# A change to a kernel

A Trainium2 kernel in raw Bass. Each change is traced through the code before it is run; then its result is given, and at the end why.

## The inputs

From the reference program:

~~~python
D_MODEL = 1024
BATCH = 1
SEQ = 256
DEPTH = 2
DA_HEADS = 4
DA_HEAD_DIM = 64
DA_V_DIM = 2 * DA_HEAD_DIM
ROPE_THETA = 500000.0
ROPE_ROT_DIM = DA_HEAD_DIM // 4
Q_BLOCK = 128
RET_HEADS = 4
RET_QK_DIM = 64
RET_V_DIM = 2 * RET_QK_DIM
RET_CHUNK = 128
RET_ROPE_THETA = 10000.0
DA_Q_W = DA_HEADS * 2 * DA_HEAD_DIM
DA_K_W = DA_HEADS * 2 * DA_HEAD_DIM
DA_V_W = DA_HEADS * DA_V_DIM
RET_Q_W = RET_HEADS * RET_QK_DIM
RET_K_W = RET_HEADS * RET_QK_DIM
RET_V_W = RET_HEADS * RET_V_DIM
RET_G_W = RET_V_W
GATE_W = 2 * D_MODEL
IN_W = DA_Q_W + DA_K_W + DA_V_W + RET_Q_W + RET_K_W + RET_V_W + RET_G_W + GATE_W
D_FF = 2816
N_EXPERTS = 8
TOP_K = 2
N_DENSE = (DEPTH + 1) // 2
N_MOE = DEPTH // 2
EPS = 1e-6
kernel_name = "hybrid_diffattn_retention_gated_moe"
_drawn_inputs = setup_inputs
def setup_inputs(seed: int = 0) -> dict:
    key = jax.random.key(seed)
    ks = jax.random.split(key, 24)
    f32 = jnp.float32
    def nrm(k, shape, fan_in):
        return jax.random.normal(k, shape, f32) * (fan_in ** -0.5)
    def gain(k, shape):
        return 1.0 + 0.05 * jax.random.normal(k, shape, f32)
    x = jax.random.normal(ks[0], (BATCH, SEQ, D_MODEL), f32)
    positions = jnp.broadcast_to(jnp.arange(SEQ, dtype=jnp.int32)[None, :], (BATCH, SEQ))
    return {
        "x": x,
        "positions": positions,
        "attn_norm": gain(ks[1], (DEPTH, D_MODEL)),
        "w_in": nrm(ks[2], (DEPTH, D_MODEL, IN_W), D_MODEL),
        "da_q_norm": gain(ks[3], (DEPTH, DA_HEAD_DIM)),
        "da_k_norm": gain(ks[4], (DEPTH, DA_HEAD_DIM)),
        "lam_q1": 0.1 * jax.random.normal(ks[5], (DEPTH, DA_HEAD_DIM), f32),
        "lam_k1": 0.1 * jax.random.normal(ks[6], (DEPTH, DA_HEAD_DIM), f32),
        "lam_q2": 0.1 * jax.random.normal(ks[7], (DEPTH, DA_HEAD_DIM), f32),
        "lam_k2": 0.1 * jax.random.normal(ks[8], (DEPTH, DA_HEAD_DIM), f32),
        "da_subln": gain(ks[9], (DEPTH, DA_V_DIM)),
        "w_proj_da": nrm(ks[10], (DEPTH, DA_V_W, D_MODEL), DA_V_W),
        "w_proj_ret": nrm(ks[11], (DEPTH, RET_V_W, D_MODEL), RET_V_W),
        "w_out": nrm(ks[12], (DEPTH, D_MODEL, D_MODEL), D_MODEL),
        "ffn_norm": gain(ks[13], (DEPTH, D_MODEL)),
        "dense_w1": nrm(ks[14], (N_DENSE, D_MODEL, D_FF), D_MODEL),
        "dense_w3": nrm(ks[15], (N_DENSE, D_MODEL, D_FF), D_MODEL),
        "dense_w2": nrm(ks[16], (N_DENSE, D_FF, D_MODEL), D_FF),
        "w_router": nrm(ks[17], (N_MOE, D_MODEL, N_EXPERTS), D_MODEL),
        "moe_w1": nrm(ks[18], (N_MOE, N_EXPERTS, D_MODEL, D_FF), D_MODEL),
        "moe_w3": nrm(ks[19], (N_MOE, N_EXPERTS, D_MODEL, D_FF), D_MODEL),
        "moe_w2": nrm(ks[20], (N_MOE, N_EXPERTS, D_FF, D_MODEL), D_FF),
    }
def setup_inputs(seed=0):
    import zlib
    import numpy as np
    out = dict(_drawn_inputs(seed))
    spreads = {}
    factors = {}
    for name, (base, spread) in spreads.items():
        noise = np.random.default_rng([zlib.crc32(name.encode()), seed]).standard_normal(out[name].shape)
        drawn = base * np.exp(spread * noise) if base else spread * noise
        out[name] = __import__('jax').numpy.asarray(drawn.astype(out[name].dtype))
    for name, factor in factors.items():
        out[name] = (out[name] * factor).astype(out[name].dtype)
    return out
~~~

## The kernel

This version passes the check below. Parts that the changes do not touch are left out, as marked.

~~~python
import math
from contextlib import ExitStack
import numpy as np
import concourse.bass as bass
from concourse import mybir
F32 = mybir.dt.float32
F32R = mybir.dt.float32r
I32 = mybir.dt.int32
U32 = mybir.dt.uint32
ALU = mybir.AluOpType
ACT = mybir.ActivationFunctionType
AX = mybir.AxisListType
P = 128
SEQ = 256
TT = SEQ // P
D = 1024
KC = D // P
# ... lines 18 to 23 left out
FF = 2816
FC = FF // P
E = 8
# ... lines 27 to 32 left out
UNIT = 2048
RAW, SPLIT = 6, 3
SLICES = FF // 256
IN_GROUPS = IN_W // 512
MIX_UNITS = 2 * IN_GROUPS + 4 + 4
FFN_UNITS = 2 * SLICES + FC // 2
WIDE = FF // 512
PIECES = WIDE + 1
MIX_BASE = [0, MIX_UNITS + FFN_UNITS]
DENSE_BASE = MIX_UNITS
MOE_BASE = MIX_BASE[1] + MIX_UNITS
OVER_BASE = MOE_BASE + E * FFN_UNITS
FEW = 64
SMALL = (2, 4, 6, 7)
BY_COUNT = {1: 0, 2: 6, 3: 1, 4: 5, 5: 2, 6: 4, 7: 3}
# ... lines 48 to 54 stand in the diff
def moe_orders():
    chain = [load for p in CHAIN for load in loads_of(p)]
    few = [load for p in SMALL for load in loads_of(p)]
    n_chain, n_few = (sum(count for _, _, count in loads) for loads in (chain, few))
    loaded, taken, done, n = [], [], 0, 0
# ... lines 60 to 72 left out
LOADS, TAKEN = moe_orders()
# ... lines 74 to 85 left out
Y_ZERO = E * P
# ... lines 87 to 89 left out
ZQK, ZV, ZR, ZRV, ZG = 0, 2048, 3072, 4096, 5120
SGA, SGB = 6144, 8192
# ... lines 92 to 95 left out
    at, out = 0, {}
# ... lines 97 to 126 left out
def build(nc, x, boot_d, positions, units_d, pairs_d, lasts_d, zeros_d, cols_d, rows_d, out):
    ctx = ExitStack()
    with ctx:
        def sb(name, shape, dt=F32):
            return ctx.enter_context(nc.sbuf_tensor(name, shape, dt))
        def sem(name):
            return ctx.enter_context(nc.semaphore(name))
# ... lines 134 to 146 left out
        sel = over("sel", 2 * TT * P)
        few_at = place[0]
        selT = over("selT", 2 * TT * P)
# ... lines 150 to 156 left out
        few_gT = over("few_gT", FC * FEW)[:, :].rearrange("p (c n) -> p c n", c=FC)
# ... lines 158 to 174 left out
        raw = sb("raw", [P, RAW, UNIT])
        wh_at = (nc.sbuf_base + 31) // 32 * 32
        wh = sb("wh", [P, SPLIT, UNIT], F32R)
        y_back_rows = nc.alloc_sbuf_tensor_at("y_back_rows", [P, D], F32, offset=wh_at)
        wl = sb("wl", [P, SPLIT, UNIT], F32R)
# ... lines 180 to 182 left out
        ys = nc.alloc_sbuf_tensor_at("ys", [P, TT, D], F32, offset=xt_at + 4 * 2 * KC * P)
# ... lines 184 to 191 left out
        y_d = nc.dram_tensor("y_rows", (Y_ZERO + 1, D), F32, kind="Internal").ap()
# ... lines 193 to 196 left out
        ident, mask, iota, before, fold, freq, g_sub, g_qk_t = (
            col(n) for n in ("ident", "mask", "iota", "before", "fold", "freq", "g_sub", "g_qk_t"))
# ... lines 199 to 237 left out
        comb = sb("comb", [P, TT, E])
# ... lines 239 to 252 left out
        ps = ctx.enter_context(nc.psum_tensor("ps", [P, 8, 512], F32))
# ... lines 254 to 263 left out
        lo_ready = sem("lo_ready")
        unit_used = sem("unit_used")
# ... lines 266 to 314 left out
        g_lo = sem("g_lo")
# ... lines 316 to 329 left out
        table_ready = sem("table_ready")
        sel_ready = sem("sel_ready")
        sel_tile = sem("sel_tile")
        gat = sem("gat")
        gat_hi = sem("gat_hi")
# ... lines 335 to 341 stand in the diff
        order_ready = sem("order_ready")
        y_back = [sem(f"y_back{r}") for r in range(4)]
        few_sig = sem("few_sig")
        few_half = sem("few_half")
# ... lines 346 to 348 left out
        few_lo = sem("few_lo")
        few_y = sem("few_y")
        few_sent = sem("few_sent")
# ... lines 352 to 356 left out
        few_sel_cp = sem("few_sel_cp")
        few_sum = [sem(f"few_sum{n}") for n in range(2)]
# ... lines 359 to 363 left out
        h_add = sem("h_add")
# ... lines 365 to 367 left out
        def l_no(p):
            return CHAIN.index(p) if isinstance(p, int) else p - len(SMALL)
# ... lines 370 to 373 left out
        def gate_places(p, s):
            bank = 6 * ((s + turn(p)) % 2)
            if s < WIDE:
                return ps[:, bank, :], ps[:, bank + 1, :], 512, slice(4 * s, 4 * s + 4)
            return ps[:, bank, 0:256], ps[:, bank, 256:512], 256, slice(4 * s, 4 * s + 2)
        def few_places(p, s):
            if s < WIDE:
                return ps[:, 2, 0:256], ps[:, 3, 0:256], 256
            return ps[:, 2, 0:P], ps[:, 2, P:2 * P], P
        def down_banks(p):
# ... lines 384 to 392 stand in the diff
            return few_no(p) * PIECES + s + 1
        def bank_free(p, s):
            return pieces_done(p, s) - 2 if s >= 2 else pieces_done(p, 0) - 1
        def boot(at, width):
            return boot_d[P * at:P * (at + width)].rearrange("(p n) -> p n", p=P)
        class Units:
# ... lines 399 to 405 left out
            def count(self, j):
                n = self.number(j)
                return self.at(used(n) if n < OVER_BASE else n + 1, self.per)
# ... lines 409 to 411 left out
            def splits(self, j):
                return self.at(self.split_no(j) + 1, self.per)
# ... lines 414 to 418 left out
            def split_slot(self, j):
                return self.split_no(j) % SPLIT
            def in_ring(self, j):
                return self.raw_slots == RAW and self.number(j) >= MOE_BASE
            def raw(self, j):
                n = self.number(j)
                if self.in_ring(j):
                    i, half = LOAD_OF[n]
                    return ring[i % RING][:, half * UNIT:(half + 1) * UNIT]
                return raw[:, n % self.raw_slots, :]
# ... lines 429 to 440 left out
        def load_unit(eng, U, j, of):
            m = U.number(j) - U.raw_slots
            if U.i is not None:
                eng.wait_ge(lo_ready, U.splits(j) - U.raw_slots)
            elif m >= 0:
                eng.wait_ge(lo_ready, SPLIT_NO[m] + 1)
            eng.dma_start(U.raw(j), of).then_inc(landed[U.number(j) % U.raw_slots], 16)
        def last_in(slots):
            return max(n for n in range(MOE_BASE) if n % RAW in slots)
        def load_ring(eng, i, e):
            p, j, count = LOADS[i]
            if i >= RING:
                q, first, n = LOADS[i - RING]
                m = NUMBER[q, first + n - 1]
                eng.wait_ge(*((unit_used, used(m)) if is_whole(m) else (lo_ready, SPLIT_NO[m] + 1)))
# ... lines 456 to 459 left out
            else:
                slots = {0: (0, 1), 2: (2, 3), 3: (4, 5)}[i]
                eng.wait_ge(lo_ready, SPLIT_NO[last_in(slots)] + 1)
            to = ring[i % RING]
            if count == 2:
                eng.dma_start(to, pairs_d[e * (FFN_UNITS // 2) + j // 2]).then_inc(loaded[i % RING], 16)
            else:
                eng.dma_start(to[:, 0:UNIT], lasts_d[e]).then_inc(loaded[i % RING], 16)
# ... lines 468 to 474 left out
        def split_hi(act, U, j):
            act.wait_ge(*U.landed(j))
            v = U.slot_free(j)
            if v is not None:
                act.wait_ge(unit_used, v)
            nc.scalar.activation(wh[:, U.split_slot(j), :], U.raw(j), ACT.Copy).then_inc(hi_ready, 1)
# ... lines 481 to 486 left out
        def split_lo(dve, U, j):
            dve.wait_ge(hi_ready, U.splits(j))
            v = U.slot_free(j)
            if v is not None:
                dve.wait_ge(unit_used, v)
            s = U.split_slot(j)
            nc.vector.tensor_tensor(wl[:, s, :], U.raw(j), wh[:, s, :].bitcast(F32),
                                    ALU.subtract).then_inc(lo_ready, 1)
        def product(o, xh, xl, bh, bl, start, stop):
            nc.tensor.matmul(o, xh, bh, start=start, stop=False)
            nc.tensor.matmul(o, xh, bl, start=False, stop=False)
            return nc.tensor.matmul(o, xl, bh, start=False, stop=stop)
# ... lines 499 to 519 left out
        def gemm_unit(pe, U, j, outs, xT, chunks, start, stop, between=None, first_tile=None):
# ... lines 521 to 540 left out
        tok = [slice(t * P, (t + 1) * P) for t in range(TT)]
        gT3 = [g[:, :].rearrange("p (c t n) -> p c t n", c=FC, t=TT) for g in (gT_h, gT_l)]
        moe_gT3 = [g[:, :].rearrange("p (c t n) -> p c t n", c=FC, t=1) for g in (moe_gT_h, moe_gT_l)]
# ... lines 544 to 550 left out
        def _(sp):
# ... lines 552 to 555 left out
            for n, (u, at, width) in enumerate(FIRST_PARTS):
                sp.dma_start(raw[:, u, at:at + width], boot(XT_PARTS[-1] + u * UNIT + at, width)).then_inc(first_part[n], 16)
# ... lines 558 to 586 left out
            with sp.If(n_over > 0):
                sp.wait_ge(unit_used, OVER_BASE)
                with sp.Fori(0, n_over) as k:
                    e = sp.value_load(otab[0:1, bass.ds(k + 8, 1)], min_val=0, max_val=E - 1)
                    U = Units(OVER_BASE, k, FFN_UNITS, SPLIT)
                    for u in range(FFN_UNITS):
                        if u < FFN_UNITS - 1:
                            of = pairs_d[e * (FFN_UNITS // 2) + u // 2][:, (u % 2) * UNIT:(u % 2 + 1) * UNIT]
                        else:
                            of = lasts_d[e]
                        load_unit(sp, U, u, of)
            out_v = out[0].rearrange("(t p) d -> p t d", p=P)
            sp.wait_ge(h_add, n_over * 4 + 6)
            sp.dma_start(out_v[:, :, 0:512], h[:, :, 0:512]).then_inc(stored, 16)
            sp.wait_ge(h_add, n_over * 4 + 7)
            sp.dma_start(out_v[:, 0, 512:D], h[:, 0, 512:D]).then_inc(stored, 16)
            sp.wait_ge(stored, 48)
        @block.gpsimd
        def _(pool):
# ... lines 606 to 610 left out
            def root(to, of):
                n_roots[0] += 1
                pool.wait_ge(ms_ready, n_roots[0])
                nc.gpsimd.tensor_tensor(to, of, nhalf[:, 0:of.shape[-1]], ALU.pow).then_inc(rs_ready, 1)
            for l in range(DEPTH):
# ... lines 616 to 637 left out
                if l == 0:
                    for e in range(1, E):
                        pool.dma_start(y_d[e * P:(e + 1) * P, :], zeros_d).then_inc(y_zero, 16)
            pool.wait_ge(unit_used, MIX_BASE[1] + MIX_UNITS)
            pool.dma_start(y_d[Y_ZERO:Y_ZERO + 1, :], zeros_d[0:1, :]).then_inc(y_sent, 16)
            def rows_in(d, n_rows, e):
                return d[0:n_rows, :].rearrange("(e r) d -> e r d", r=P)[e]
            def store_rows(p, e):
                pool.wait_ge(y_cp, 2 * l_no(p) + 2)
                pool.wait_ge(y_sent, 16 + 16 * l_no(p))
                pool.dma_start(rows_in(y_d, Y_ZERO, e), ys[:, 0, :]).then_inc(y_sent, 16)
            def few_store_rows(p, e):
# ... lines 650 to 658 stand in the diff
                           for p in range(1, E)]
            for p, j in IN_USE:
                if j == FFN_UNITS - 1 and p in CHAIN:
                    store_rows(p, order[p])
                elif j == FFN_UNITS - 1 and p != SMALL[-1]:
                    few_store_rows(p, order[p])
            pool.wait_ge(y_sent, 16 + 16 * len(CHAIN))
            pool.wait_ge(few_sent, 32 * (len(SMALL) - 1))
# ... lines 667 to 673 left out
        def _(act):
# ... lines 675 to 706 left out
            def mixers(l):
                U = Units(MIX_BASE[l])
                gain = g_attn[:, l, :]
                if l == 0:
                    first = mx(ZQK, KC)
# ... lines 712 to 735 left out
                def evac(g):
                    act.wait_ge(unit_used, U.count(2 * g + 1))
                    if g == 0:
                        act.wait_ge(rs_ready, ROOTS * l + 1)
                    for t in range(TT):
                        acc = ps[:, 2 * (g % 2) + t, :]
                        if g < 2:
                            to = mx(ZQK + t * 1024 + g * 512, 512)
                        elif g < 6:
                            to = mx((ZR, ZRV, ZG, ZV)[g - 2] + t * 512, 512)
                        else:
                            to = mx((SGA, SGB)[(g - 6) // 2] + t * 1024 + (g % 2) * 512, 512)
# ... lines 748 to 759 left out
                def exps(k):
                    act.wait_ge(nb_ready, 3 * l + k + 1)
                    for c in range(2):
                        for hd in ((0, 1), (2, 3), (0, 1, 2, 3))[k]:
                            t, n = (1, SEQ) if k < 2 else (0, P)
                            bank = (6, 6, 4)[k] + c
# ... lines 766 to 784 left out
                def yt(r):
                    act.wait_ge(yt_tr, 4 * l + r + 1)
                    c = 2 * (r % 2)
                    to = YR_h[:, c:c + 2].rearrange("p c t n -> p c (t n)") if r < 2 else two_chunks(0, c)
# ... lines 789 to 846 left out
            def h_copy(r):
                act.wait_ge(xt_tr, 8 + r + 1)
                nc.scalar.activation(XT_f[:, 2 * r:2 * r + 2, :], ps[:, 4 + r, :].rearrange("p (a n) -> p a n", a=2),
                                     ACT.Copy).then_inc(xf_act, 1)
            def half_squares(half, tiles=range(TT)):
                to = mx(ZQK, 2048).rearrange("p (t n) -> p t n", t=TT)
# ... lines 853 to 857 left out
            def dense():
                def sigm(j):
                    act.wait_ge(unit_used, Units(DENSE_BASE).count(2 * j + 1))
# ... lines 861 to 898 left out
            for t in range(TT):
                act.wait_ge(logit, t + 1)
                nc.scalar.activation(lgT[:, tok[t]], ps[:, 2 * t, 0:P], ACT.Copy).then_inc(lgt_cp, 1)
            half_squares(1, (1,))
            def gathered_hi(base):
                for n in range(2):
                    act.wait_ge(gat, base + n + 1)
                    nc.scalar.activation(XT_h[:, 4 * n:4 * n + 4, 0], ps[:, 6 + n, :].rearrange("p (c n) -> p c n", c=4),
                                         ACT.Copy).then_inc(gat_hi, 1)
# ... lines 908 to 910 left out
            def few_rows_whole(p):
                for n in range(2):
                    act.wait_ge(few_rows_tr, few_no(p) + n + 1)
                    nc.scalar.activation(few_X[:, 4 * n:4 * n + 4], ps[:, FEW_ROWS[n], :].rearrange("p (c a n) -> p c a n", c=4, a=2),
                                         ACT.Copy).then_inc(few_rows, 1)
            def rows_hi(p, n):
                act.wait_ge(xr_tr, 2 * (l_no(p) - 1) + n + 1)
                nc.scalar.activation(XT_h[:, 4 * n:4 * n + 4, 0],
                                     ps[:, rows_bank(p) + n, :].rearrange("p (c n) -> p c n", c=4),
                                     ACT.Copy).then_inc(xr_hi, 1)
            def sigm(p, U, j0, s):
                z, _, width, _ = gate_places(p, s)
                act.wait_ge(unit_used, U.count(j0 + 4 * s + 1))
                act.wait_ge(g_half, pieces_done(p, s) - 1)
                nc.scalar.activation(moe_sgm[:, 0:width], z, ACT.Sigmoid).then_inc(sig_done, 1)
            def hi(p, s):
                _, _, width, chunks = gate_places(p, s)
                act.wait_ge(g_tr, pieces_done(p, s))
# ... lines 929 to 931 left out
            def few_sigm(p, U, s):
                z, _, width = few_places(p, s)
                act.wait_ge(unit_used, U.count(4 * s + 1))
                if few_done(p, s) > 1:
                    act.wait_ge(few_half, few_done(p, s) - 1)
                nc.scalar.activation(few_sgm[:, 0:width], z, ACT.Sigmoid).then_inc(few_sig, 1)
            def few_copy(p, s):
                act.wait_ge(few_tr, few_done(p, s))
# ... lines 940 to 945 left out
            def few_unit(p, U, j):
# ... lines 947 to 952 left out
                if u == 0:
                    few_sigm(p, U, WIDE)
                    few_copy(p, WIDE - 1)
                if u == 1:
                    few_copy(p, WIDE)
                if u == 8 and few_no(p) % 2 == 1 and few_no(p) + 1 < len(SMALL):
                    few_rows_whole(SMALL[few_no(p) + 1])
                if u == 6 and p == SMALL[-1]:
                    act.wait_ge(few_sel_tr, 1)
                    nc.scalar.activation(selT[:, 0:SEQ], ps[:, TURNED, 0:SEQ], ACT.Copy).then_inc(few_sel_cp, 1)
# ... lines 963 to 972 stand in the diff
                if u < 0 and k == 2:
                    sigm(p, U, 0, s)
                if u < 0 and k == 3 and s >= 1:
                    hi(p, s - 1)
                if u == 0:
                    sigm(p, U, 0, WIDE)
                    hi(p, WIDE - 1)
# ... lines 980 to 985 left out
                if u == 6 and scatter is not None:
                    act.wait_ge(st_tr, scatter)
                    nc.scalar.activation(selT[:, 0:SEQ], ps[:, 6, 0:SEQ], ACT.Copy).then_inc(st_cp, 1)
                then = ahead_of(U, j)
                if then is not None and not (scatter is None and (p, j) == (0, 0)):
                    split_hi(act, *then)
                if u == SLICES - 1:
# ... lines 993 to 999 stand in the diff
            def late_expert(p, U, first, scatter):
                gathered_hi(first)
                for j in range(AHEAD):
                    split_hi(act, U, j)
                for j in range(FFN_UNITS):
                    large_unit(p, U, j, scatter)
# ... lines 1006 to 1019 left out
            act.wait_ge(h_add, n_over * 4 + 8)
            act.dma_start(out[0, P:SEQ, 512:D], h[:, 1, 512:D]).then_inc(stored, 16)
        @block.tensor
        def _(pe):
            def transpose(o, i):
                return nc.tensor.transpose(o, i, ident)
# ... lines 1026 to 1039 left out
            def mixers(l):
# ... lines 1041 to 1058 left out
                def ret_scores(hd):
                    part = slice((hd % 2) * HD, (hd % 2 + 1) * HD)
                    q, k = retT[part, hd // 2], retT[part, 2 + hd // 2]
                    bank = 4 + hd % 2
# ... lines 1063 to 1104 left out
                for n in range(2 * IN_GROUPS):
# ... lines 1106 to 1110 left out
                    outs = [(ps[:, 2 * (g % 2) + t, :], t) for t in range(TT)]
# ... lines 1112 to 1183 left out
                for u in range(4):
# ... lines 1185 to 1187 left out
                    outs = [(ps[:, 2 * n + t, :], t) for t in range(TT)]
# ... lines 1189 to 1191 left out
            def dense():
                U = Units(DENSE_BASE)
                def g_transposes(j):
                    pe.wait_ge(g_ready, j + 1)
                    if j >= 2:
                        pe.wait_ge(g_lo, j - 1)
# ... lines 1198 to 1203 left out
                for j in range(SLICES):
                    if j >= 2:
                        pe.wait_ge(g_ready, j - 1)
                    outs = [(ps[:, 2 * (j % 2) + t, :], t) for t in range(TT)]
# ... lines 1208 to 1217 left out
                for u in range(SLICES - 2):
                    pe.wait_ge(g_lo, u + 1)
# ... lines 1220 to 1222 left out
                pe.wait_ge(g_lo, SLICES)
                pe.wait_ge(lo_ready, U.splits(FFN_UNITS - 1))
                for n in range(2):
                    for u in (SLICES - 2, SLICES - 1):
                        s = U.split_slot(2 * SLICES + u)
                        for a in range(2):
                            b = slice(a * D + n * 512, a * D + (n + 1) * 512)
                            for banks, t in down_outs:
                                last = product(ps[:, banks[n], :], gT3[0][:, 2 * u + a, t], gT3[1][:, 2 * u + a, t],
                                               wh[:, s, b], wl[:, s, b], False, u == SLICES - 1 and a == 1)
                            if n == 1 and u == SLICES - 2 and a == 0:
                                norm_T(2, 0)
                        if n == 1:
# ... lines 1236 to 1254 stand in the diff
                for _ in range(WARM):
                    nc.tensor.matmul(ps[:, 7, 0:P], ones[:, :], ones[:, :], start=True, stop=True)
            warm_up()
            mixers(0)
            dense()
# ... lines 1260 to 1269 left out
            def keep_busy_wide():
                pe.wait_ge(lo_ready, SPLIT_NO[MOE_BASE] + 1)
# ... lines 1272 to 1295 left out
            for t in range(TT):
                pe.wait_ge(lgt_cp, t + 1)
                nc.tensor.matmul(ps[:, 2 * t + 1, 0:E], lgT[:, tok[t]], fold, start=True, stop=True).then_inc(logit, 1)
# ... lines 1299 to 1323 left out
            def gather_rows(p):
                pe.wait_ge(chain_sel, l_no(p))
# ... lines 1326 to 1349 left out
            def g_transposes(p, s):
                width = gate_places(p, s)[2]
                pe.wait_ge(g_ready, pieces_done(p, s))
                pe.wait_ge(g_lo, pieces_done(p, s) - 1)
                for a in range(width // P):
                    last = transpose(ps[:, TURNED, a * P:(a + 1) * P], moe_gbuf[:, a * P:(a + 1) * P])
                last.then_inc(g_tr, 1)
            def scatter(p, b, q, r):
                n, t = divmod(r, 2)
                if r == 0:
                    pe.wait_ge(st_cp, q)
                if t == 0:
                    pe.wait_ge(y_cp, 2 * l_no(p) + n + 1)
# ... lines 1363 to 1384 stand in the diff
                z1, z3, _, _ = gate_places(p, s)
                if k == 0:
                    pe.wait_ge(g_ready, bank_free(p, s))
                if s < WIDE:
                    gemm_unit(pe, U, j0 + j, [((z1, z3)[k // 2], b)], (XT_h, XT_l),
                              range(4 * (k % 2), 4 * (k % 2) + 4), k % 2 == 0, k % 2 == 1)
                else:
                    gemm_unit(pe, U, j0 + j, [(ps[:, 6 * ((s + turn(p)) % 2), :], b)], (XT_h, XT_l),
                              range(4 * k, 4 * k + 4), k == 0, k == 1)
            def large_unit(p, U, j, x_ready, scatter_at=None):
                u = j - 2 * SLICES
                if u < 0:
# ... lines 1397 to 1399 left out
                    if j == 4 and not (isinstance(p, int) and p == 0):
                        pe.wait_ge(y_cp, 2 * l_no(p))
# ... lines 1402 to 1405 left out
                if u == 2 and scatter_at is None and p != CHAIN[-1]:
                    gather_rows(CHAIN[l_no(p) + 1])
                if u == 5 and scatter_at is not None:
                    sel_transposes(p, 0, None)
                if scatter_at is not None and u >= SLICES - 2:
# ... lines 1411 to 1418 stand in the diff
                pe.wait_ge(few_ready, few_done(p, s))
                if few_done(p, s) > 1:
                    pe.wait_ge(few_lo, few_done(p, s) - 1)
                for a in range(few_places(p, s)[2] // P):
                    last = transpose(ps[:, FEW_TURNED, a * P:(a + 1) * P], few_gbuf[:, a * P:(a + 1) * P])
                last.then_inc(few_tr, 1)
            def few_halves(o, x, of, start, stop):
                for half in range(2):
                    at = slice(half * FEW, (half + 1) * FEW)
                    last = nc.tensor.matmul(o[at], x, of[half], start=start, stop=stop, tile_position=(0, half * FEW))
                return last
            def few_gate_unit(p, U, j):
# ... lines 1431 to 1434 left out
                if j == 2 and few_no(p) > 0:
                    pe.wait_ge(few_y, 2 * few_no(p))
                if s > 0 and k == 0:
                    pe.wait_ge(few_half, few_done(p, s - 1))
                if s > 0 and k == 2:
                    pe.wait_ge(few_ready, few_done(p, s - 1))
                pe.wait_ge(*U.landed(j))
                w = U.raw(j).rearrange("p (c n) -> p c n", c=4)
                for a in range(4):
                    c = 4 * (k % 2) + a
                    if s < WIDE:
                        o, of = (z1, z3)[k // 2], [w[:, a, half * width:(half + 1) * width] for half in range(2)]
                    else:
                        o = ps[:, 2, 0:2 * P].rearrange("p (z n) -> p z n", z=2)
                        by_matrix = w[:, a, :].rearrange("p (z h n) -> p z h n", z=2, h=2)
                        of = [by_matrix[:, :, half] for half in range(2)]
                    last = few_halves(o, few_X[:, c, few_no(p) % 2, :], of, c == 0, c == KC - 1)
# ... lines 1452 to 1463 stand in the diff
                u = j - 2 * SLICES
                if u < 0:
                    few_gate_unit(p, U, j)
                    if k == 1 and s >= 1:
                        few_transposes(p, s - 1)
                    return
                few_down_unit(p, U, u)
                if u == 0:
                    few_transposes(p, WIDE)
                if u == 6 and few_no(p) % 2 == 1 and few_no(p) + 1 < len(SMALL):
                    few_gather_rows(SMALL[few_no(p) + 1])
                if u == 5 and p == SMALL[-1]:
                    pe.wait_ge(few_sel, len(SMALL) // 2 + 1)
                    for t in range(TT):
                        last = transpose(ps[:, TURNED, tok[t]], sel[:, t * SEQ:t * SEQ + P])
                    last.then_inc(few_sel_tr, 1)
                if u == SLICES - 1 and p == SMALL[-1]:
                    few_scatter()
# ... lines 1482 to 1493 stand in the diff
                    few_gather_rows(SMALL[0])
                if p in SMALL:
                    few_unit(p, units_of(p), j)
                else:
                    large_unit(p, units_of(p), j, (xr_lo, 2 * l_no(p) - 1) if p else (gat_lo, 1))
# ... lines 1499 to 1501 left out
            with pe.If(n_over > 0):
                with pe.Fori(0, n_over) as k:
                    pe.wait_ge(h_add, k * 4 + 8)
# ... lines 1505 to 1509 left out
        def _(dve):
# ... lines 1511 to 1515 left out
            tt, ts, stt = nc.vector.tensor_tensor, nc.vector.tensor_scalar, nc.vector.scalar_tensor_tensor
# ... lines 1517 to 1576 left out
            def norm_factors(n):
                dve.wait_ge(sq_done, 2 * n + 2)
                ts(ssq[:, 0:TT], ssq[:, 0:TT], 1.0 / D, EPS, ALU.mult, ALU.add).then_inc(ms_ready, 1)
# ... lines 1580 to 1602 left out
            def mixers(l):
                U = Units(MIX_BASE[l])
                gain = g_attn[:, l, :]
                if l == 0:
                    first = mx(ZQK, KC)
# ... lines 1608 to 1629 left out
                def decay_scores(hd):
                    dve.wait_ge(ret_s, 4 * l + hd + 1)
                    bank = 4 + hd % 2
# ... lines 1633 to 1869 left out
            for t in range(TT):
                dve.wait_ge(logit, 3 + t)
                of = ps[:, 2 * t + 1, 0:E]
# ... lines 1873 to 1914 left out
            def expert_order():
# ... lines 1916 to 1919 left out
                key = load[:, 1, 1:E]
# ... lines 1921 to 1995 left out
            def gate(p, s):
                z, _, width, _ = gate_places(p, s)
                dve.wait_ge(sig_done, pieces_done(p, s))
                dve.wait_ge(g_tr, pieces_done(p, s) - 1)
                tt(moe_gbuf[:, 0:width], z, moe_sgm[:, 0:width], ALU.mult).then_inc(g_half, 1)
            def up(p, U, j0, s):
                _, v, width, _ = gate_places(p, s)
                dve.wait_ge(unit_used, U.count(j0 + min(4 * s + 3, 2 * SLICES - 1)))
                dve.wait_ge(g_half, pieces_done(p, s))
                tt(moe_gbuf[:, 0:width], v, moe_gbuf[:, 0:width], ALU.mult).then_inc(g_ready, 1)
            def lo(p, s):
                _, _, width, chunks = gate_places(p, s)
                dve.wait_ge(g_hi, pieces_done(p, s))
                tt(moe_gT3[1][:, chunks, 0], ps[:, TURNED, 0:width].rearrange("p (a n) -> p a n", n=P),
                   moe_gT3[0][:, chunks, 0].bitcast(F32), ALU.subtract).then_inc(g_lo, 1)
            def rows_lo(p, n):
                dve.wait_ge(xr_hi, 2 * (l_no(p) - 1) + n + 1)
                tt(XT_l[:, 4 * n:4 * n + 4, 0], ps[:, rows_bank(p) + n, :].rearrange("p (c n) -> p c n", c=4),
                   XT_h[:, 4 * n:4 * n + 4, 0].bitcast(F32), ALU.subtract).then_inc(xr_lo, 1)
            def add_rows(r):
                t, a = divmod(r, 2)
                dve.wait_ge(y_back[r], 16)
                if a == 1:
                    dve.wait_ge(h_add, r)
                stt(h[:, t, :], back[r][:, 0:D], tw[:, 1 + a, t:t + 1], h[:, t, :], ALU.mult, ALU.add)\
                    .then_inc(h_add, 1)
            def add_back(q, e, r):
                n, t = divmod(r, 2)
                dve.wait_ge(sc_done, q * 4 + (r - 3))
                dve.wait_ge(h_add, q * 4 + 4)
                v = h[:, t, n * 512:(n + 1) * 512]
                stt(v, ps[:, 4 + r, :], comb[:, t, bass.ds(e, 1)], v, ALU.mult, ALU.add).then_inc(h_add, 1)
            def few_gate(p, s):
                z, _, width = few_places(p, s)
                dve.wait_ge(few_sig, few_done(p, s))
                if few_done(p, s) > 1:
                    dve.wait_ge(few_tr, few_done(p, s) - 1)
                tt(few_gbuf[:, 0:width], z, few_sgm[:, 0:width], ALU.mult).then_inc(few_half, 1)
            def few_up(p, U, s):
                _, v, width = few_places(p, s)
                dve.wait_ge(unit_used, U.count(min(4 * s + 3, 2 * SLICES - 1)))
                dve.wait_ge(few_half, few_done(p, s))
                tt(few_gbuf[:, 0:width], v, few_gbuf[:, 0:width], ALU.mult).then_inc(few_ready, 1)
            def few_copy(p, s):
                dve.wait_ge(few_hi, few_done(p, s))
# ... lines 2041 to 2045 left out
                ins.then_inc(few_lo, 1)
            def few_unit(p, U, j):
# ... lines 2048 to 2059 left out
                if u == 1:
                    few_copy(p, WIDE)
                if u == 3 and few_no(p) % 2 == 1 and few_no(p) + 1 < len(SMALL):
                    few_select(SMALL[few_no(p) + 1:few_no(p) + 3])
                if u == 2 and p == SMALL[-1]:
                    few_select_last()
            def few_add(r):
                n, t = divmod(r, 2)
                dve.wait_ge(few_sum[n], t + 1)
                dve.wait_ge(h_add, 4)
                v = h[:, t, n * 512:(n + 1) * 512]
                stt(v, ps[:, FEW_SUMS[r], :], comb[:, t, bass.ds(few_last, 1)], v, ALU.mult, ALU.add).then_inc(h_add, 1)
            def large_unit(p, U, j, scatter_at=None):
                s, k = divmod(j, 4)
                u = j - 2 * SLICES
                first = isinstance(p, int) and p == 0
                if u < 0 and k == 0 and s >= 1:
                    up(p, U, 0, s - 1)
                if u < 0 and k == 2:
                    gate(p, s)
# ... lines 2080 to 2113 left out
            few_last = None
            for p, j in IN_USE:
                if p in SMALL:
                    if (p, j) == (SMALL[-1], 0):
                        dve.wait_ge(order_ready, 1)
                        few_last = dve.value_load(otab[0:1, 1 + BY_COUNT[p]:2 + BY_COUNT[p]], min_val=1, max_val=MIDDLE)
# ... lines 2120 to 2134 left out
def unit_order(inp):
# ... lines 2136 to 2138 left out
    def unit(chunks):
        order.append(np.stack(chunks, 1).reshape(P, 4 * 512))
# ... lines 2141 to 2153 left out
    def ffn(w1, w3, w2, wide):
        w1, w3, w2 = rows_by_chunk(w1), rows_by_chunk(w3), rows_by_chunk(w2)
        for s in range(wide):
            for w in (w1, w3):
                for half in range(2):
                    unit([w[half * 4 + c][:, s * 512:(s + 1) * 512] for c in range(4)])
        for j in range(2 * wide, SLICES):
# ... lines 2161 to 2168 stand in the diff
    for e in range(E):
        ffn(inp["moe_w1"][0][e], inp["moe_w3"][0][e], inp["moe_w2"][0][e], WIDE)
    assert len(order) == OVER_BASE
    return np.stack(order)
def packed(inp):
# ... lines 2174 to 2215 left out
~~~

## The check

Each version is built for the chip and then run in the instruction-level simulator with its race detector on. The run must end, and the outputs must be finite and agree with the reference within bounds. A version can fail by a data race, a semaphore race, a deadlock, NaN or inf, wrong values, a read of memory that it has not written, or a refusal by the build. The simulator fills memory that was never written with NaN and refuses most reads of bytes that still belong to an earlier tile. The race detector takes semaphore waits and drains, with what follows from them, as order. Queue order serves between TensorE's matmuls and transposes, except in the row-tile case below; on another engine it does not order a compute instruction's write after an earlier compute instruction's read, whatever the distance. It also counts as data races, when nothing orders them, two engines on one PSUM bank and 32-partition quadrant, reads included; two matmuls from different row tiles of one tiling mode into one bank and quadrant; and two Pool instructions in which different Q7 cores both read or both write the same 16 partitions, the cores being counted from each operand's start partition. A wait on an engine's compute instruction covers its earlier compute instructions. Most reads of SBUF or PSUM bytes last written under another tensor's name are refused, padding included.

## Change 1, to the kernel above

~~~diff
--- before.py
+++ after.py
@@ -48,7 +48,7 @@
 MIDDLE = E - 1
 LARGE = MIDDLE - len(SMALL)
 CHAIN = tuple(p for p in range(E) if p not in SMALL)
-FEW_FROM, FEW_ALONE = 6, 12
+FEW_FROM, FEW_ALONE = 6, 16
 RING = 5
 def loads_of(p):
     return [(p, j, min(2, FFN_UNITS - j)) for j in range(0, FFN_UNITS, 2)]
@@ -335,7 +335,6 @@
         gat_lo = sem("gat_lo")
         st_tr = sem("st_tr")
         st_cp = sem("st_cp")
-        y_first = sem("y_first")
         y_cp = sem("y_cp")
         y_sent = sem("y_sent")
         yidx_ready = sem("yidx_ready")
@@ -384,9 +383,11 @@
             return (6, 7) if turn(p) else (0, 1)
         def rows_bank(p):
             return down_banks(p)[0]
-        TURNED, FEW_TURNED, FEW_DOWN = 4, 5, 3
+        TURNED, FEW_TURNED = 4, 5
         FEW_ROWS = (2, 5)
         FEW_SUMS = (0, 1, 6, 7)
+        def few_down_banks(p):
+            return (3, 6) if p == SMALL[-1] else (3, 3)
         def pieces_done(p, s):
             return SLICES + l_no(p) * PIECES + s + 1
         def few_done(p, s):
@@ -650,9 +651,10 @@
                 pool.wait_ge(few_y, 2 * few_no(p) + 2)
                 if few_no(p) > 0:
                     pool.wait_ge(few_sent, 32 * few_no(p))
-                for n in range(2):
-                    pool.dma_start(rows_in(y_d, Y_ZERO, e)[0:FEW, n * 512:(n + 1) * 512],
-                                   ys[n * FEW:(n + 1) * FEW, 1, 0:512]).then_inc(few_sent, 16)
+                for half in range(2):
+                    to = rows_in(y_d, Y_ZERO, e)[0:FEW, :].rearrange("r (n h d) -> r h n d", n=2, h=2)[:, half]
+                    of = ys[half * FEW:(half + 1) * FEW, 1, 0:512].rearrange("p (n d) -> p n d", n=2)
+                    pool.dma_start(to, of).then_inc(few_sent, 16)
             pool.wait_ge(y_zero, 16 * MIDDLE)
             pool.wait_ge(order_ready, 1)
             order = [0] + [pool.value_load(otab[0:1, 1 + BY_COUNT[p]:2 + BY_COUNT[p]], min_val=1, max_val=MIDDLE)
@@ -963,10 +965,10 @@
                 if u == SLICES - 1:
                     if few_no(p) > 0:
                         act.wait_ge(few_sent, 32 * few_no(p))
-                    act.wait_ge(unit_used, U.count(j))
                     for n in range(2):
+                        act.wait_ge(unit_used, U.count(j - 1 + n if p == SMALL[-1] else j))
                         at = slice(256 * n, 256 * n + 256)
-                        nc.scalar.activation(ys[:, 1, at], ps[:, FEW_DOWN, at], ACT.Copy).then_inc(few_y, 1)
+                        nc.scalar.activation(ys[:, 1, at], ps[:, few_down_banks(p)[n], at], ACT.Copy).then_inc(few_y, 1)
             def large_unit(p, U, j, scatter=None):
                 s, k = divmod(j, 4)
                 u = j - 2 * SLICES
@@ -993,7 +995,7 @@
                     if isinstance(p, int) and p > 0:
                         act.wait_ge(y_sent, 16 + 16 * l_no(p))
                     banks = down_banks(p)
-                    act.wait_ge(y_first, l_no(p) + 1)
+                    act.wait_ge(unit_used, U.count(j - 1))
                     nc.scalar.activation(ys[:, 0, 0:512], ps[:, banks[0], :], ACT.Copy).then_inc(y_cp, 1)
                     act.wait_ge(unit_used, U.count(j))
                     nc.scalar.activation(ys[:, 0, 512:D], ps[:, banks[1], :], ACT.Copy).then_inc(y_cp, 1)
@@ -1236,19 +1238,22 @@
                             last.then_inc(unit_used, 1)
                     if n == 0:
                         last.then_inc(down_half, 1)
-            def down_unit(pe, U, j, outs, gT, u, halves=None):
+            def down_unit(pe, U, j, outs, gT, u):
                 pe.wait_ge(lo_ready, U.splits(j))
                 s = U.split_slot(j)
-                steps = [(a, n) for a in range(2) for n in range(2)]
-                if halves is not None:
-                    steps.sort(key=lambda step: step[1])
-                for a, n in steps:
-                    b = slice(a * D + n * 512, a * D + (n + 1) * 512)
-                    for banks, t in outs:
-                        last = product(ps[:, banks[n], :], gT[0][:, 2 * u + a, t], gT[1][:, 2 * u + a, t],
-                                       wh[:, s, b], wl[:, s, b], u == 0 and a == 0, u == SLICES - 1 and a == 1)
-                    if halves is not None and (a, n) == (1, 0):
-                        last.then_inc(halves, 1)
+                for a in range(2):
+                    for n in range(2):
+                        b = slice(a * D + n * 512, a * D + (n + 1) * 512)
+                        for banks, t in outs:
+                            last = product(ps[:, banks[n], :], gT[0][:, 2 * u + a, t], gT[1][:, 2 * u + a, t],
+                                           wh[:, s, b], wl[:, s, b], u == 0 and a == 0, u == SLICES - 1 and a == 1)
+                last.then_inc(unit_used, 1)
+            def down_half_unit(pe, U, j, banks, gT, n):
+                pe.wait_ge(lo_ready, U.splits(j))
+                s = U.split_slot(j)
+                for a in range(4):
+                    c, b = FC - 4 + a, slice(a * 512, (a + 1) * 512)
+                    last = product(ps[:, banks[n], :], gT[0][:, c, 0], gT[1][:, c, 0], wh[:, s, b], wl[:, s, b], False, a == 3)
                 last.then_inc(unit_used, 1)
             def warm_up():
                 pe.wait_ge(pool_const, 2)
@@ -1363,22 +1368,10 @@
                 nc.tensor.matmul(ps[:, 4 + r, :], selT[:, b * SEQ + t * P:b * SEQ + (t + 1) * P],
                                  ys[:, b, n * 512:(n + 1) * 512], start=True, stop=True).then_inc(sc_done, 1)
             def last_units(p, b, U, j0, q):
+                pe.wait_ge(g_lo, pieces_done(p, WIDE))
                 for n in range(2):
-                    for u in (SLICES - 2, SLICES - 1):
-                        if n == 0:
-                            pe.wait_ge(g_lo, pieces_done(p, u // 2))
-                        pe.wait_ge(lo_ready, U.splits(j0 + u))
-                        s = U.split_slot(j0 + u)
-                        for a in range(2):
-                            at = slice(a * D + n * 512, a * D + (n + 1) * 512)
-                            last = product(ps[:, down_banks(p)[n], :], moe_gT3[0][:, 2 * u + a, 0], moe_gT3[1][:, 2 * u + a, 0],
-                                           wh[:, s, at], wl[:, s, at], False, u == SLICES - 1 and a == 1)
-                        if n == 1:
-                            last.then_inc(unit_used, 1)
-                            scatter(p, b, q, u - (SLICES - 2))
-                    if n == 0:
-                        last.then_inc(y_first, 1)
-                for r in range(2, 4):
+                    down_half_unit(pe, U, j0 + SLICES - 2 + n, down_banks(p), moe_gT3, n)
+                for r in range(4):
                     scatter(p, b, q, r)
             def gate_unit(p, b, U, j, j0=0):
                 s, k = divmod(j, 4)
@@ -1411,8 +1404,12 @@
                     if u == SLICES - 2:
                         last_units(p, 0, U, 2 * SLICES, scatter_at)
                     return
+                if u >= SLICES - 2:
+                    pe.wait_ge(g_lo, pieces_done(p, WIDE))
+                    down_half_unit(pe, U, j, down_banks(p), moe_gT3, u - (SLICES - 2))
+                    return
                 pe.wait_ge(g_lo, pieces_done(p, u // 2))
-                down_unit(pe, U, j, [(down_banks(p), 0)], moe_gT3, u, y_first if u == SLICES - 1 else None)
+                down_unit(pe, U, j, [(down_banks(p), 0)], moe_gT3, u)
                 if u == 0:
                     g_transposes(p, WIDE)
             def few_transposes(p, s):
@@ -1452,12 +1449,28 @@
                 last.then_inc(unit_used, 1)
             def few_down_unit(p, U, u):
                 j = 2 * SLICES + u
-                pe.wait_ge(few_lo, few_done(p, u // 2))
+                n = u - (SLICES - 2)
+                pe.wait_ge(few_lo, few_done(p, u // 2 if n < 0 else WIDE))
                 pe.wait_ge(*U.landed(j))
-                w = U.raw(j).rearrange("p (a n d) -> p a n d", a=2, n=2)
-                for a in range(2):
-                    last = few_halves(ps[:, FEW_DOWN, :], few_gT[:, 2 * u + a, :], [w[:, a, n] for n in range(2)],
-                                      u == 0 and a == 0, u == SLICES - 1 and a == 1)
+                banks = few_down_banks(p)
+                if u == 0 and p == SMALL[-1]:
+                    pe.wait_ge(y_cp, 2 * len(CHAIN))
+                if n < 0:
+                    w = U.raw(j).rearrange("p (a n h d) -> p a h n d", a=2, n=2, h=2)
+                    for a in range(2):
+                        x, first = few_gT[:, 2 * u + a, :], u == 0 and a == 0
+                        if banks[0] == banks[1]:
+                            o = ps[:, banks[0], :].rearrange("p (n d) -> p n d", n=2)
+                            last = few_halves(o, x, [w[:, a, half] for half in range(2)], first, False)
+                        else:
+                            for m in range(2):
+                                o = ps[:, banks[m], m * 256:(m + 1) * 256]
+                                last = few_halves(o, x, [w[:, a, half, m] for half in range(2)], first, False)
+                else:
+                    w = U.raw(j).rearrange("p (a h d) -> p a h d", a=4, h=2)
+                    for a in range(4):
+                        last = few_halves(ps[:, banks[n], n * 256:(n + 1) * 256], few_gT[:, FC - 4 + a, :],
+                                          [w[:, a, half] for half in range(2)], False, a == 3 and (n == 1 or banks[0] != banks[1]))
                 last.then_inc(unit_used, 1)
             def few_unit(p, U, j):
                 s, k = divmod(j, 4)
@@ -1482,12 +1495,14 @@
             def few_scatter():
                 pe.wait_ge(few_sel_cp, 1)
                 pe.wait_ge(y_cp, 2 * len(CHAIN))
-                pe.wait_ge(few_y, 2 * len(SMALL))
-                for t in range(TT):
-                    for n in range(2):
-                        at = slice(n * FEW, (n + 1) * FEW)
-                        nc.tensor.matmul(ps[:, FEW_SUMS[2 * n + t], :], selT[at, tok[t]], ys[at, 1, 0:512],
-                                         start=True, stop=True).then_inc(few_sum[n], 1)
+                for n in range(2):
+                    pe.wait_ge(few_y, 2 * len(SMALL) - 1 + n)
+                    for t in range(TT):
+                        for half in range(2):
+                            at = slice(half * FEW, (half + 1) * FEW)
+                            last = nc.tensor.matmul(ps[:, FEW_SUMS[2 * n + t], half * 256:(half + 1) * 256], selT[at, tok[t]],
+                                                    ys[at, 1, n * 256:(n + 1) * 256], start=True, stop=True)
+                        last.then_inc(few_sum[n], 1)
             gather(1)
             for p, j in IN_USE:
                 if (p, j) == (0, FEW_FROM - 2):
@@ -2161,8 +2176,11 @@
             at = slice(j * 256, (j + 1) * 256)
             for half in range(2):
                 unit([np.concatenate([w1[half * 4 + c][:, at], w3[half * 4 + c][:, at]], 1) for c in range(4)])
-        for c in range(0, FC, 2):
+        for c in range(0, FC - 4 if wide else FC, 2):
             unit([w2[c][:, 0:512], w2[c][:, 512:D], w2[c + 1][:, 0:512], w2[c + 1][:, 512:D]])
+        if wide:
+            for n in range(2):
+                unit([w2[c][:, n * 512:(n + 1) * 512] for c in range(FC - 4, FC)])
     mixer(0)
     ffn(inp["dense_w1"][0], inp["dense_w3"][0], inp["dense_w2"][0], 0)
     mixer(1)
~~~

### Trace

1. The hunks in order.
- `FEW_ALONE` 12 to 16: interleave of SMALL and CHAIN units in `LOADS`, `TAKEN`, `IN_USE`.
- Semaphore `y_first` removed.
- `FEW_DOWN` replaced by `few_down_banks`: (3, 3), or (3, 6) for p = 7.
- `few_store_rows`: new views of `y_d` and `ys[:, 1]`, still two increments of 16 on `few_sent`.
- ScalarE `few_unit`: `unit_used` wait per n, source bank `few_down_banks(p)[n]`.
- ScalarE `large_unit`: `y_first` wait becomes `unit_used >= U.count(j - 1)`.
- `down_unit` loses `halves`; new `down_half_unit`.
- `last_units` uses `down_half_unit`; four scatters follow.
- TensorE `large_unit`: u = 9, 10 use `down_half_unit`.
- `few_down_unit`: new layout, banks 3 and 6, new `y_cp` wait.
- `few_scatter`: per (n, t), two matmuls into bank `FEW_SUMS[2n + t]`, columns `half * 256`, operands from partitions `half * 64`.
- Host `ffn`: last two wide down units repacked by column half.

2. Host packing. FC = 22, SLICES = 11, WIDE = 5, FFN_UNITS = 22 + 11 = 33. With `wide`, `range(0, 18, 2)` gives 9 units for chunks 0 to 17, then 2 units for chunks 18 to 21, columns `n * 512`. The total of 11 down units keeps `len(order) == OVER_BASE`. Dense is called with `wide` = 0, so its range stays `FC` and its loop over `(SLICES - 2, SLICES - 1)` sees the old layout.

3. `down_half_unit`. For u = 9 (j = 31), n = 0: a = 0..3 gives c = 18..21, b = `a * 512`, which is `w2[18 + a][:, 0:512]`, into `banks[0]`. For u = 10, n = 1 the columns are 512:1024, into `banks[1]`. Every matmul has start False on banks opened at `u == 0 and a == 0`, and each bank receives chunks 0 to 17 from `down_unit` plus 18 to 21 here. Are chunks 20, 21 of `moe_gT3` ready at u = 9? They come from piece s = 5 (`slice(4 * s, 4 * s + 2)`), and `pe.wait_ge(g_lo, pieces_done(p, WIDE))` covers that, in `large_unit` and in `last_units`. The transposes behind it were issued at u = 0, so the wait can be met.

4. The replaced `y_first` wait. At u = 10, j = 32, ScalarE waits `U.count(31)`, the increment on the last matmul of unit u = 9. That matmul is the final write to `banks[0]`. Unit u = 10 itself writes `banks[1]` only, a different bank (0/1 or 6/7). The second copy waits `U.count(32)`. In `last_units`, `scatter` waits `y_cp >= 2 * l_no(p) + n + 1`, and both `unit_used` increments now precede all four scatters, so ScalarE can supply both counts: no cycle. Scatter banks 4 to 7 are touched later than before, never earlier.

5. `few_down_unit` for p = 2, 4, 6, banks (3, 3). For n < 0, `"p (a n h d) -> p a h n d"` gives d = 2048 / 8 = 256. `w[:, a, half]` is [128, 2, 256], output column `n * 512 + half * 256 + d`. It lands at bank 3, partitions `half * 64`, columns `n * 256 + d`. For u = 9, 10, `"p (a h d)"` with a = 4, h = 2 gives d = 256, chunk 18 + a, written to columns `n * 256`. The meaning agrees: partition half h, column (n, d). The start flag at u = 0, a = 0 covers whole-bank columns on quadrants 0-1 for half 0 and 2-3 for half 1; later matmuls accumulate. ScalarE waits `U.count(j)` for both copies, after the last write.

6. `few_store_rows`. Destination `"r (n h d) -> r h n d"` at `[:, half]` is [64, 2, 256] at column `n * 512 + half * 256`. Source `ys[half * 64:(half + 1) * 64, 1, 0:512]` as (n d) is [64, 2, 256]. Shapes and layout match step 5, and `few_sent` still rises by 32 per expert.

7. p = 7, banks (3, 6). At u = 0 the new wait `y_cp >= 2 * len(CHAIN)` = 8 means all four chain experts have been copied out, so bank 6 is free of ScalarE's `y_cp` read and of earlier chain pieces. Can 8 be reached before TensorE blocks? That depends on `IN_USE` under `FEW_ALONE` = 16, built in lines that are left out. Start flags: m = 0 opens bank 3 columns 0:256, m = 1 opens bank 6 columns 256:512, separate banks, so neither clears the other's bits. ScalarE n = 0 waits `U.count(31)` and reads bank 3 while u = 10 writes bank 6; n = 1 waits `U.count(32)`. These are kept apart by bank.

8. `few_scatter`, bank 6 reuse. `FEW_SUMS[2]` = 6 is written at n = 1, t = 0, after `few_y >= 8`. The eighth increment is ScalarE's copy out of bank 6, which closes that read against the write. n = 0 waits `few_y >= 7` and reads `ys[at, 1, 0:256]`, written by the seventh copy. `few_sum[n]` gets one increment per t, as `few_add` expects with `t + 1`. Values: half h writes columns `h * 256` with output columns `n * 512 + h * 256`, matching `h[:, t, n * 512:(n + 1) * 512]`. The second start clears bits only, so the first half's data stays.

9. `few_scatter`, row tiles. Trip n = 0, t = 0, bank 0:
- half 0: `selT[0:64, tok[0]]`, `ys[0:64, 1, 0:256]`, output `ps[:, 0, 0:256]`.
- half 1: `selT[64:128, tok[0]]`, `ys[64:128, 1, 0:256]`, output `ps[:, 0, 256:512]`.

K is 64 in both. The Trainium skill, "TensorE: Matmul & The Clock Gate", states that the row tile position follows the operands' start partition in SBUF, so these are row tiles 0 and 64 of one tiling mode. Both outputs span 128 partitions, so all four quadrants of bank 0 are written by both. Is anything between them? The loop body holds only the matmul; the waits `few_sel_cp`, `y_cp` and `few_y` all precede half 0, and only `last` increments. The check does not accept queue order across row tiles of one tiling mode that write one bank and quadrant. The Trainium skill, "PSUM — Partial Sum Buffer", says different row tiles may not access one bank at the same time, that software must synchronise them, and that such writes into one bank and quadrant raised the collision error. The old code sent row tile 0 to banks 0, 1 and row tile 64 to banks 6, 7, which is why it was clean. The same pair recurs at bank 1 (n = 0, t = 1), bank 6 and bank 7. This is an unordered pair on every schedule, outside any `If`.

10. Weighing. Packing, counts, flags and the replaced waits close in steps 2 to 8. The new interleave rests on unprinted lines and could only possibly hang earlier. The pair in step 9 is certain once `few_scatter` runs. The forecast is a data race, reported as a PSUM conflict at the two row-tile matmuls into bank 0.

Verdict before the run: it fails with a data race (chance of passing: 6 in 100).

### Result

The version failed with a data race.

~~~text
PsumBankConflict: PSUM bank conflict (core 0): PE WRITE(ps) and the earlier PE WRITE(ps) both use PSUM bank 0, partitions 0-31, and nothing orders them: the earlier instruction is PE instruction #5264 and engine PE is only synchronized with PE instructions through #5255. PSUM collision: two Tensor Engine matmuls from different row tiles (stationary operands at SBUF partitions 0 and 64, tiling mode 64x128) write the same PSUM bank quadrant (partitions 0-127 and 0-127) without ordering. The PE array runs different row tiles of one tiling mode concurrently; on trn2 this is NRT error 1004 (PSUM_COLLISION) at 4 or more fp32 columns per matmul and silently wrong sums at 1-2 columns.
Prior Instruction I-9516 :  PE Matmult wait:S[few_y]>=7 out=[dt.float32@ps_set:[[4096, 128], [1, 256]]] in=[dt.float32@ys_76_set+1024:[[2048, 64], [1, 256]], dt.float32@selT_54_set:[[512, 64], [1, 128]]] start_tensor_calc=True stop_tensor_calc=True tile_size=(64, 128) tile_position=(0, 0) 
Current Instruction I-9517 :  PE Matmult out=[dt.float32@ps_set+256:[[4096, 128], [1, 256]]] in=[dt.float32@ys_76_set+132096:[[2048, 64], [1, 256]], dt.float32@selT_54_set+32768:[[512, 64], [1, 128]]] start_tensor_calc=True stop_tensor_calc=True tile_size=(64, 128) tile_position=(64, 0)  update:S[few_sum0]++1
~~~

## Trying a fix

Step 9 found it: I-9516 at `tile_position=(0, 0)` and I-9517 at `tile_position=(64, 0)` are its halves 0 and 1 in bank 0. This repair orders completion inside each of the four bank pairs; a semaphore there keeps the new column layout and `few_add`.

~~~diff
--- before.py
+++ after.py
@@ -336,4 +336,5 @@
         st_tr = sem("st_tr")
         st_cp = sem("st_cp")
+        few_row_tile = sem("few_row_tile")
         y_cp = sem("y_cp")
         y_sent = sem("y_sent")
@@ -1501,6 +1502,10 @@
                         for half in range(2):
                             at = slice(half * FEW, (half + 1) * FEW)
+                            if half == 1:
+                                pe.wait_ge(few_row_tile, 2 * n + t + 1)
                             last = nc.tensor.matmul(ps[:, FEW_SUMS[2 * n + t], half * 256:(half + 1) * 256], selT[at, tok[t]],
                                                     ys[at, 1, n * 256:(n + 1) * 256], start=True, stop=True)
+                            if half == 0:
+                                last.then_inc(few_row_tile, 1)
                         last.then_inc(few_sum[n], 1)
             gather(1)
~~~

Half 0 raises `few_row_tile` to 1, 2, 3, 4 over the four pairs, and half 1 waits for exactly that count, so each pair is ordered and no wait lacks its increment. `few_sum[n]` keeps its counts. The new semaphore takes the place of the removed `y_first`. The remaining risk is a fault hidden behind this one, in the early `few_add` reads or the overflow experts; banks and waits there appear sound. Chance of passing: 88 in 100.

The patched version passed the check.

The pass confirms that a wait on `few_row_tile` between the two halves cures the fault; the patched version was not run on a chip. The layout and `few_add` stay, and what is given up is the overlap of the two row tiles inside each bank. Issuing half 0 for both values of t before half 1 should also serve by the code, with one wait per n; that order was not run. The forecast's word on the overflow experts rests partly on left-out lines.

## Why change 1 failed

The Trainium skill, "PSUM — Partial Sum Buffer", gives the rule: different row tiles may not write one bank and quadrant at once, and disjoint columns do not help. Before the change, each bank in `few_scatter` received one row tile only. A chip would be harmed: that page reports error 1004 at four or more fp32 columns per matmul, and these write 256.

The trace in hindsight. Step 9 decided it, by reading the row tiles from the start partitions of `selT[at, ...]` and `ys[at, ...]`. Step 7 left open whether `y_cp` reaches 8 under `FEW_ALONE` = 16, since `IN_USE` is built in left-out lines; TensorE got past that wait into `few_scatter`, so it is met. Steps 4 and 7 took `U.count` on trust from `used`, which is not printed; the patched version passed with those waits unchanged. The repeats at banks 1, 6 and 7 in step 9 follow from the code; the message reports bank 0 only.

To carry over. When a change packs matmuls whose SBUF operands start at different partitions (0 and 64 here) into one PSUM bank, list row tile, bank and 32-partition quadrants for each matmul. Where two row tiles of one tiling mode write one bank and quadrant, in whatever columns, give them separate banks or order the writes, for example with a semaphore wait.
